# A change to a kernel

A Trainium2 kernel in Tile. Each change is traced through the code before it is run; then its result is given, and at the end why.

## The inputs

From the reference program:

~~~python
D_MODEL = 1024
BATCH = 1
SEQ = 256
DEPTH = 1
HEAD_DIM = 64
ROT_DIM = HEAD_DIM // 4
ROPE_THETA = 500000.0
NORM_EPS = 1e-6
NEG_INF = -1e30
BIG = 1e30
A_HEADS = 8
A_BLOCK = 256
A_TOPK = 3
A_QBLOCK = 64
B_HEADS = 8
B_KV_HEADS = 2
B_GROUP = B_HEADS // B_KV_HEADS
CMP_LEN = 32
CMP_STRIDE = 16
CMP_HIDDEN = 256
SLC_BLOCK = 64
SLC_TOPN = 16
WINDOW = 512
B_QBLOCK = 64
PEER_HEADS = 8
PEER_NKEYS = 128
PEER_N = PEER_NKEYS * PEER_NKEYS
PEER_QDIM = 256
PEER_HALF = PEER_QDIM // 2
PEER_TOPK = 16
PEER_CHUNK = 128
A_WIDTH = A_HEADS * HEAD_DIM
B_WIDTH = B_HEADS * HEAD_DIM
B_KV_WIDTH = B_KV_HEADS * HEAD_DIM
N_BRANCH = 2
IN_COLS = 3 * A_WIDTH + B_WIDTH + 6 * B_KV_WIDTH + 3 * B_HEADS + N_BRANCH * D_MODEL
DEPTH_2 = 2
N_MIXERS = 2
N_CONV_LAYERS = (DEPTH_2 + 1) // 2
N_HGRN_LAYERS = DEPTH_2 // 2
CONV_WIDTH = 31
HGRN_EXPAND = 128
HGRN_HEADS = D_MODEL // HGRN_EXPAND
HGRN_KDIM = HGRN_EXPAND
HGRN_VDIM = D_MODEL // HGRN_HEADS
HGRN_FDIM = HGRN_HEADS * HGRN_KDIM
def setup_inputs(seed=0):
    out = dict(first_inputs(seed))
    for name, value in second_inputs(seed + 1).items():
        if name != "x":
            out[name + "_2"] = value
    for name, value in third_inputs(seed + 2).items():
        if name != "x":
            out[name + "_3"] = value
    return out
def setup_inputs(seed=0):
    import zlib
    import numpy as np
    out = dict(_drawn_inputs(seed))
    spreads = {}
    factors = {'a_q_g': 3.279,
     'a_k_g': 2.7,
     'b_q_g': 2.785,
     'b_kc_g': 4.495,
     'b_ks_g': 3.954,
     'b_kw_g': 3.834,
     'cmp_pos_k': 3.462,
     'cmp_k_b1': 6.951,
     'cmp_k_b2': 22.114,
     'cmp_v_b1': 4.129,
     'sinks_3': 8.0,
     'conv_out_g_3': 11.135,
     'cmp_v_b2': 3.093,
     'attn_out_g_3': 4.841}
    for name, (base, spread) in spreads.items():
        noise = np.random.default_rng([zlib.crc32(name.encode()), seed]).standard_normal(out[name].shape)
        drawn = base * np.exp(spread * noise) if base else spread * noise
        out[name] = __import__('jax').numpy.asarray(drawn.astype(out[name].dtype))
    for name, factor in factors.items():
        out[name] = (out[name] * factor).astype(out[name].dtype)
    return out
~~~

## The kernel

This version passes the check below. Parts that the changes do not touch are left out, as marked.

~~~python
from contextlib import ExitStack, nullcontext
import numpy as np
import concourse.bass as bass
from concourse import mybir
from concourse.masks import make_identity
F32 = mybir.dt.float32
F32R = mybir.dt.float32r
BF16 = mybir.dt.bfloat16
I32 = mybir.dt.int32
U16 = mybir.dt.uint16
U32 = mybir.dt.uint32
AF = mybir.ActivationFunctionType
# ... lines 13 to 15 left out
S = 256
D = 1024
META = 16
SM = S + META
EPS = 1e-6
LEAD = 2
FL = 3
ML = 3
TT = 0
HL = 2
class Core:
    def __init__(self, tc, ctx, a):
# ... lines 28 to 32 left out
        self.last = self.done = None
        self.sm = ctx.enter_context(tc.tile_pool(name="sm", bufs=4))
        self.ps = ctx.enter_context(tc.tile_pool(name="ps", bufs=1, space=PSUM))
# ... lines 36 to 43 left out
        self.raw = ctx.enter_context(self.tc.tile_pool(name="raw", bufs=3))
        self.slots, self.turn, self.early = [], 0, []
# ... lines 46 to 54 left out
        self.wk = ctx.enter_context(self.tc.tile_pool(name="wk", bufs=1))
# ... lines 56 to 59 left out
        return self.wk.tile([128, D], F32, tag="xn", name="xn", bufs=2)
    def acc(self, shape=(128, 512), name="acc"):
        return self.ps.tile(list(shape), F32, tag="acc", bufs=4, name=name)
    def tp(self, shape=(128, 4, 128), dt=F32, name="tp", tag=None):
        if tag is None:
            self.flip ^= 1
            tag = "tp" if self.flip else "tq"
        return self.ps.tile(list(shape), dt, tag=tag, bufs=2, name=name)
    def stream(self, src, pool=False):
        nc = self.nc
        n = src.shape[-1]
        r = self.load(src)
        self.turn = (self.turn + 1) % len(self.slots)
        split = self.slots[self.turn]
        h, l = (split.tile([128, 2048], F32R, tag=x, name=x)[:, :n] for x in ("wh", "wl"))
        eng = nc.gpsimd if pool else nc.vector
        for i in range(2):
            c = slice(i * n // 2, (i + 1) * n // 2)
            nc.scalar.copy(h[:, c], r[:, c])
            with self.tc.issue_after(self.last.ins) if self.last else nullcontext():
                eng.tensor_tensor(l[:, c], r[:, c], h[:, c].bitcast(F32), op=OP.subtract)
        return h, l
    def load(self, src):
        if self.early:
            return self.early.pop(0)
        r = self.raw.tile([128, 2048], F32, tag="raw", name="raw")[:, :src.shape[-1]]
        self.nc.sync.dma_start(r, src)
        return r
    def split(self, hi, lo, src):
        self.nc.scalar.copy(hi, src)
        self.done = self.nc.vector.tensor_tensor(lo, src, hi.bitcast(F32), op=OP.subtract)
# ... lines 91 to 95 left out
    def row(self, name, n=D, src=None, pool=None, tag=None, p=128):
        src = self.a[name] if src is None else src
        t = (pool or self.wk).tile([128, n], F32, tag=tag or f"row{n}", name="row", bufs=1 if pool else self.row_bufs.get(n, 2))[:p]
        self.nc.scalar.dma_start(t, bass.AP(tensor=src.tensor, offset=src.offset, ap=[[0, p], [1, n]]))
        return t
# ... lines 101 to 107 left out
    def rstd(self, parts, n, p=128):
        nc = self.nc
        ss = self.sm.tile([128, 2], F32, tag="ss", name="ss")[:p]
        for i, part in enumerate(parts):
# ... lines 112 to 115 left out
        if len(parts) == 2:
# ... lines 117 to 133 left out
    def post_norm(self, t, acc, g, scale, gn=None):
# ... lines 135 to 141 left out
        if gn is not None:
            self.pre_norm(t, gn)
    def residual(self, t, acc, gn):
# ... lines 145 to 147 left out
        self.pre_norm(t, gn)
    def to_T(self, xn, hi, lo, t, nb, kb0=0, scale=None):
        for h in range(nb // 4):
            pt = self.tp()
# ... lines 152 to 155 left out
            ho, lo_ = hi[:, k, t * 128:(t + 1) * 128], lo[:, k, t * 128:(t + 1) * 128]
# ... lines 157 to 163 left out
    def cols_steps(self, w, done, pool=False):
        N = w.shape[-1] // 4
        m = w.shape[0]
        lead = min(m, 2 if len(self.slots) > 3 else 1)
        for js in [tuple(range(lead))] + [(j,) for j in range(lead, m)]:
            ch = {j: [self.stream(w[j, c], pool and c == 1) for c in range(2)] for j in js}
            for t in range(2):
                for j in js:
                    p = self.acc()[:, :N]
                    ts = slice(t * 128, t * 128 + 128)
                    for c in range(2):
                        h, l = ch[j][c]
                        for b in range(4):
                            k = c * 4 + b
                            n = slice(b * N, b * N + N)
                            self.mm3(p, self.xh[:, k, ts], self.xl[:, k, ts], h[:, n], l[:, n],
                                     k == 0, k == 7)
                        if c == 1:
                            done(j, t, p)
                        yield
    def linear_cols(self, w, done, pool=False):
        for _ in self.cols_steps(w, done, pool):
            pass
    def linear_stat(self, hl, i, ps):
        h, l = (x.rearrange("p (e k m) -> p e k m", e=2, k=8)[:, i] for x in hl)
        n = ps.shape[-1]
        for kb in range(8):
            self.mm3(ps, h[:, kb], l[:, kb], self.xh[:, kb, :n], self.xl[:, kb, :n], kb == 0, kb == 7)
    def lead(self, ch, done):
        for t in range(2):
            ts = slice(t * 128, t * 128 + 128)
            for c, hl in enumerate(ch):
                h, l = (x.rearrange("p (e k m) -> p k e m", e=2, k=8) for x in hl)
                p = self.acc((128, 2, 128))
                for kb in range(8):
                    self.mm3(p, self.xh[:, kb, ts], self.xl[:, kb, ts], h[:, kb], l[:, kb], kb == 0, kb == 7)
                yield done(c, t, p)
    def pair(self, hl, between=lambda: None):
        ps = self.acc((128, 2, S))
        self.linear_stat(hl, 0, ps[:, 0])
        between()
        self.linear_stat(hl, 1, ps[:, 1])
        return ps[:, 0], ps[:, 1]
    def stat_pairs(self, chunk, n, lead=0, row=None):
        last = self.done
        rows = {}
        def done(c, t, p):
            rows[c, t] = r = row(c, t)
            self.nc.scalar.copy(r, p.rearrange("p e m -> p (e m)"))
        def turned(c):
            ps = self.acc((128, 2, S))
            for i in range(2):
                for t in range(2):
                    self.nc.tensor.transpose(ps[:, i, t * 128:t * 128 + 128], rows[c, t][:, i * 128:i * 128 + 128],
                                             self.ident)
            return ps[:, 0], ps[:, 1]
        for i, _ in enumerate(self.lead([chunk(c) for c in range(lead)], done)):
            if i > lead:
                yield turned(i - lead - 1)
        for c in range(lead, n):
            self.last = last if lead and c < lead + 2 else None
            hl = chunk(c)
            if c == lead and lead:
                pair = self.acc((128, 2, S))
                self.linear_stat(hl, 0, pair[:, 0])
                yield turned(lead - 1)
                self.linear_stat(hl, 1, pair[:, 1])
                yield pair[:, 0], pair[:, 1]
            else:
                yield self.pair(hl)
    def linear_rows(self, w, hi, lo, done, tail=3, pool=0):
        nk = w.shape[0]
        acc = [[self.acc(name=f"o{t}{h}") for h in range(2)] for t in range(2)]
        def part(t, c, hl, hs=(0, 1)):
            ts = slice(t * 128, t * 128 + 128)
            for b in range(2):
# ... lines 240 to 246 left out
                for h in hs:
                    mm(acc[t][h], lo[:, k, ts], wv[0][:, h], start=False, stop=sp)
        for c in range(nk - tail):
            hl = self.stream(w[c], c < pool)
            for t in range(2):
                part(t, c, hl)
        last = [self.stream(w[c], c < pool) for c in range(nk - tail, nk)]
        for t in range(2):
            for h in range(2):
                for i, hl in enumerate(last):
                    part(t, nk - tail + i, hl, (h,))
            done(t, acc[t])
NEG = -1e30
def weave(main, side, n):
    for i, _ in enumerate(main):
        for _ in range(n(i)):
            next(side, None)
def head_norm(k, pool, ps, nh, gain, tag, p=128):
    nc = k.nc
    v = ps.rearrange("p (h d) -> p h d", d=64)
    sq = k.xn()[:p, :nh * 64]
    nc.scalar.activation(sq, ps, AF.Square)
    ss = k.sm.tile([128, 8], F32, tag="hss", name="hss")[:p, :nh]
    nc.vector.tensor_reduce(ss, sq.rearrange("p (h d) -> p h d", d=64), axis=AX.X, op=OP.add)
# ... lines 271 to 275 left out
def rope(k, pool, q, nh, cs, sn, p=128):
    nc = k.nc
    a = pool.tile([128, 8, 16], F32, tag="ra", name="ra", bufs=2)[:p, :nh]
    b = pool.tile([128, 8, 16], F32, tag="rb", name="rb", bufs=2)[:p, :nh]
    bc = lambda t, lo, n: t[:, None, lo:lo + n].to_broadcast([p, nh, n])
# ... lines 281 to 284 left out
def attend(k, pool, p, q, segs, v, identb, sink=None):
# ... lines 286 to 290 left out
    ns = [n for _, n, _ in segs(0)]
    off = [sum(ns[:i]) for i in range(len(ns) + 1)]
    nk = off[-1]
    def scores(c):
        hs = heads[c]
        hsl = slice(hs[0], hs[1] + 1, 2)
        ps = k.tp((128, 2, 256))[:p]
        for i, h in enumerate(hs):
# ... lines 299 to 307 left out
        P = pool.tile([128, 2, 256], F32, tag="w2k", name="P", bufs=5)[:p]
        for i, h in enumerate(hs):
# ... lines 310 to 312 left out
    def transposed(c, P):
        pt = k.tp((128, 2, len(ns), p))
        PT = pool.tile([128, 2, 2, 128], F32, tag="PT", name="PT", bufs=2)
        for i in range(2):
            for s, n in enumerate(ns):
                nc.tensor.transpose(pt[:n, i, s, :], P[:, i, off[s]:off[s] + n], k.ident[:p, :p])
        for s0, s1 in ([(0, len(ns))] if min(ns) == max(ns) else [(s, s + 1) for s in range(len(ns))]):
            n = ns[s0]
            if c % 2:
                nc.scalar.copy(PT[:n, :, s0:s1, :p], pt[:n, :, s0:s1])
# ... lines 323 to 325 left out
    def product(c, PT):
        for i, h in enumerate(heads[c]):
            for s, n in enumerate(ns):
# ... lines 329 to 353 left out
class Block1:
    def __init__(self, k, pool):
        self.k, self.pool = k, pool
    def consts(self):
        k, pool, nc, a = self.k, self.pool, self.k.nc, self.k.a
        self.gain = {n: k.row(n, 64, pool=pool, tag="g" + n) for n in
# ... lines 360 to 382 left out
        self.b2 = [k.row(n, 64, pool=pool, tag=n) for n in ("cmp_k_b2", "cmp_v_b2")]
    def tiles(self):
        p = self.pool
        self.qT = {n: p.tile([128, 4, S], F32, name="qT" + n) for n in "ab"}
# ... lines 387 to 396 left out
    def heads_T(self, src, dst, t):
        k = self.k
        pt = k.tp()
        for i in range(4):
            k.nc.tensor.transpose(pt[:, i, :], src[:, i * 128:(i + 1) * 128], k.ident)
        k.nc.scalar.copy(dst[:, :, t * 128:(t + 1) * 128], pt)
# ... lines 403 to 412 left out
    def group(self, j, t, ps):
        k, nc, pool = self.k, self.k.nc, self.pool
        self.flush(1)
        if j == 0:
            self.qk(t, ps, "a_q_g", self.qT["a"])
        elif j == 1:
            self.qk(t, ps, "a_k_g", self.kaT)
        elif j == 2:
            nc.scalar.copy(self.va[:, t], ps)
        elif j == 3:
            self.qk(t, ps, "b_q_g", self.qT["b"])
        elif j == 4:
            cd = pool.tile([128, 4, 2, 64], F32, tag="w2k", name="cd", bufs=5)
            v = ps[:, 0:256].rearrange("p (c d) -> p c d", d=64)
            nc.scalar.copy(cd, v[:, :, None, :].to_broadcast([128, 4, 2, 64]))
            pt = k.tp()
# ... lines 429 to 431 left out
            nc.scalar.copy(self.tT2[0:64, :, o:o + 128], pt[0:64])
            if t == 0:
                nc.scalar.copy(self.tT2[64:128, :, 0:127], pt[64:128, :, 1:128])
            else:
                nc.scalar.copy(self.tT2[64:128, :, 127:255], pt[64:128])
            self.kv2(t, ps[:, 256:384], "b_ks_g", 0)
            nc.scalar.copy(self.vs[:, t], ps[:, 384:512])
        else:
            self.kv2(t, ps[:, 0:128], "b_kw_g", 2)
            nc.scalar.copy(self.vw[:, t], ps[:, 128:256])
# ... lines 442 to 446 left out
    def mgate(self, j, t, ps):
        k, nc = self.k, self.k.nc
        if t == 0:
            self.brow[j] = k.row(None, 512, src=k.a["b_merge"][j * 512:(j + 1) * 512])
        m = self.mg[:, t, j * 512:(j + 1) * 512]
        nc.vector.tensor_tensor(m, ps, self.brow[j], op=OP.add)
        nc.scalar.activation(m, m, AF.Tanh, scale=0.5)
    def compress(self):
        k, nc, pool = self.k, self.k.nc, self.pool
        h1 = pool.tile([128, 2, 2, 30], F32, name="h1")
        b1 = k.row("cmp_b1", 512)
        zs = []
        for kv in range(2):
            X = pool.tile([128, 16, 2, 15], F32, tag="PcT", name="Xc")
            Xs = [pool.tile([128, 16, 30], F32R, tag="w2k", name="Xs", bufs=5) for i in range(2)]
            src = self.tT2[:, kv * 2:kv * 2 + 2, :].rearrange("p g (n j a) -> p j g n a", j=8, a=2)[:, :, :, :, 0]
            for half in range(2):
                jj = slice(half * 8, half * 8 + 8)
                nc.vector.tensor_tensor(
                    X[:, jj], src[:, :, :, half:half + 15],
# ... lines 467 to 469 left out
            for c in range(2):
                wh, wl = (x.rearrange("p (j n) -> p j n", n=256) for x in k.stream(k.a["cmp_w1"][kv, c]))
# ... lines 472 to 479 left out
        for kv in range(2):
            pt = k.tp((128, 2, 30))
            for hb in range(2):
                nc.tensor.transpose(pt[:, hb], zs[kv][:, hb * 128:hb * 128 + 128], k.ident[:30, :30])
            nc.scalar.copy(h1[:, kv], pt)
# ... lines 485 to 502 left out
        pt = k.tp()
        for g in range(2):
            nc.tensor.transpose(pt[:, g, :15], kd[:, g].rearrange("p a d -> p (a d)"), k.ident[:15, :15])
        nc.scalar.copy(self.kcT, pt[:, 0:2, 0:15])
    def attend(self, t, qT, kT, v):
        return attend(self.k, self.pool, 128, lambda h: qT[64 * (h % 2):64 * (h % 2) + 64, h // 2, t * 128:(t + 1) * 128],
# ... lines 509 to 511 left out
    def cmp_scores(self, t):
        k, nc, pool = self.k, self.k.nc, self.pool
        s = pool.tile([128, 8, 15], F32, tag="sc", name="sc", bufs=2)
        for q in range(2):
            ps = k.tp((128, 4, 15))
            r = slice(64 * q, 64 * q + 64)
            for i in range(4):
                nc.tensor.matmul(ps[:, i, :], self.qT["b"][r, i, t * 128:(t + 1) * 128], self.kcT[r, i // 2, :],
# ... lines 520 to 532 left out
    def cmp_out(self, s):
        k, nc, pool = self.k, self.k.nc, self.pool
        PT = pool.tile([15, 8, 128], F32, tag="PcT", name="PcT")
        for q in range(2):
            pt = k.tp()
            for i in range(4):
                nc.tensor.transpose(pt[:15, i, :], s[:, q * 4 + i, :], k.ident)
            nc.scalar.copy(PT[:, q * 4:q * 4 + 4, :], pt[:15])
# ... lines 541 to 544 left out
    def attention(self, t):
        k, nc, pool = self.k, self.k.nc, self.pool
        flat = lambda y: y.rearrange("p h d -> p (h d)")
        o, r = yield from self.attend(t, self.qT["a"], lambda hp: self.kaT[:, hp],
                                      lambda kb, h: self.va[:, kb, h * 64:(h + 1) * 64])
# ... lines 550 to 560 left out
        for b in (1, 2):
            kk, vv = 2 * (b - 1), (self.vs, self.vw)[b - 1]
            steps = self.attend(t, self.qT["b"], lambda hp: self.kT2[:, kk + hp // 2],
                                lambda kb, h: vv[:, kb, (h // 4) * 64:(h // 4) * 64 + 64])
            yield next(steps)
# ... lines 566 to 576 left out
    def merge(self):
        k, nc, pool = self.k, self.k.nc, self.pool
        M = [k.xn() for t in range(2)]
        for h in range(2):
            ch = [k.stream(k.a["w_up_" + n][h, 0]) for n in "ab"]
            for t in range(2):
                ts = slice(t * 128, t * 128 + 128)
                c = slice(h * 512, h * 512 + 512)
                for i, n in enumerate("ab"):
                    ps = k.acc()
                    for b in range(4):
                        yh, yl = self.yT[n]
                        nn = slice(b * 512, b * 512 + 512)
                        k.mm3(ps, yh[:, b, ts], yl[:, b, ts], ch[i][0][:, nn], ch[i][1][:, nn], b == 0, b == 3)
# ... lines 591 to 598 left out
    def run(self):
        k, nc, a, pool = self.k, self.k.nc, self.k.a, self.pool
        g = k.row("norm1_g")
# ... lines 602 to 604 left out
        next(steps)
# ... lines 606 to 608 left out
        for _ in steps:
# ... lines 610 to 616 left out
        weave(self.compress(), mg, lambda i: 4)
        for t in range(2):
            weave(self.attention(t), mg, lambda i: i % 2)
        for _ in mg:
            pass
        self.merge()
        gn = k.row("norm2_g")
        k.linear_rows(a["w_out"], k.xh, k.xl, lambda t, acc: k.residual(t, acc, gn), tail=2)
class Peer:
    AHEAD = 50
# ... lines 627 to 631 left out
    def consts(self):
        k = self.k
        tl = lambda n, sh, dt=F32: self.rp.tile(sh, dt, name=n)
# ... lines 635 to 641 left out
        self.iT = [tl(f"iT{j}", [128, S], BF16) for j in range(2)]
        self.gT = [tl(f"gT{j}", [128, S], BF16) for j in range(3)]
    def top16(self, vals, idx, src, n):
        nc = self.k.nc
        r = self.rp.tile([128, 128], F32, tag="mr", name="mr", bufs=2)[:, :n]
        nc.vector.max(vals[:, 0:8], src)
        nc.vector.max_index(idx[:, 0:8], vals[:, 0:8], src)
        nc.vector.match_replace(r, in_to_replace=vals[:, 0:8], in_values=src, imm_value=-3.0e38)
        nc.vector.max(vals[:, 8:16], r)
        nc.vector.max_index(idx[:, 8:16], vals[:, 8:16], r)
    def routing(self):
        k, nc, pool = self.k, self.k.nc, self.rp
        self.consts()
        for b in range(4):
            qT = pool.tile([128, 4, S], F32, tag="g8", name="qpT", bufs=3)
            parts = []
            for c in range(2):
                hl = k.stream(k.a["peer_wq"][b * 2 + c], pool=b > 0)
                parts += [(hl, i, k.acc((128, S))) for i in range(2)]
            for i, p in enumerate(parts):
                k.linear_stat(*p)
                nc.scalar.copy(qT[:, i], p[2])
            for t in range(2):
                ps = k.tp(tag="tp")
                for i in range(4):
                    nc.tensor.matmul(ps[:, i, :], qT[:, i, t * 128:(t + 1) * 128], self.keys[:, i % 2, :],
                                     start=True, stop=True)
                s = pool.tile([128, 4, 128], F32, tag="oh", name="ssb", bufs=8)
                nc.scalar.copy(s, ps)
                for i in range(4):
                    h = b * 2 + i // 2
                    v, ix = ((self.v1, self.i1), (self.v2, self.i2))[i % 2]
                    self.top16(v[:, t, h], ix[:, t, h], s[:, i], 128)
                yield
        for t in range(2):
            cand = pool.tile([128, 8, 112], F32, tag="g8", name="cand", bufs=3)
            v1, v2 = self.v1[:, t], self.v2[:, t]
            for o, lo, hi, m in ((0, 0, 4, 16), (64, 4, 16, 4)):
                nc.vector.tensor_tensor(
                    cand[:, :, o:o + (hi - lo) * m].rearrange("p h (i j) -> p h i j", j=m),
                    v1[:, :, lo:hi, None].to_broadcast([128, 8, hi - lo, m]),
                    v2[:, :, None, 0:m].to_broadcast([128, 8, hi - lo, m]), op=OP.add)
# ... lines 684 to 716 left out
            for j in range(2):
# ... lines 718 to 728 left out
                pt = k.tp((128, 128), tag="tp")
                nc.tensor.transpose(pt, idx, k.ident)
                nc.scalar.copy(self.iT[j][:, t * 128:(t + 1) * 128], pt)
                yield
            pt = k.tp((128, 128), tag="tp")
            nc.tensor.transpose(pt, g.rearrange("p k h -> p (k h)"), k.ident)
            r = f("res")
            nc.scalar.copy(r, pt)
# ... lines 737 to 742 left out
        for t in range(2):
            n = self.GRP
            for q in range(128 // n):
                c = slice(t * 128 + q * n, t * 128 + q * n + n)
                gt = pool.tile([128, 128, n], F32, tag="g8", name="gt", bufs=3)
                for w in range(n // 8):
                    c = slice(t * 128 + q * n + w * 8, t * 128 + q * n + w * 8 + 8)
                    oh = lambda n_: pool.tile([128, 128, 8], BF16, tag="oh", name=n_, bufs=8)
                    B, E = oh("B"), oh("E")
# ... lines 752 to 754 left out
                    A = [oh(f"A{j}") for j in range(3)]
                    for j in (2, 0, 1):
                        (nc.gpsimd if j == 2 else nc.vector).tensor_tensor(A[j], E, bc(self.gT[j]), op=OP.mult)
                    for z in range(2):
                        ps = k.tp(tag="tp")
# ... lines 760 to 764 left out
                        nc.scalar.copy(gt[:, :, o:o + 4], ps.rearrange("p i n -> p n i"))
                    yield
                nc.scalar.dma_start(self.gd[:, t * (128 // n) + q], gt)
    def up(self):
        k, nc = self.k, self.k.nc
        for c in range(64):
            hl = k.stream(k.a["peer_u"][c], pool=(c < 8 or c % 2 == 1) and c < self.AHEAD // 2)
            for i in range(2):
                ps = k.tp((128, S), tag="tq")
                k.linear_stat(hl, i, ps)
                g = self.pool.tile([128, S], F32, tag="ga", name="ga", bufs=self.AHEAD)
                nc.scalar.activation(g, ps, AF.Gelu_apprx_tanh)
                self.ga[c * 2 + i] = g
            yield
    def down(self, up, gn):
        k, nc, pool = self.k, self.k.nc, self.rp
        acc = [[k.acc(name=f"o{t}{h}") for h in range(2)] for t in range(2)]
        mm = nc.tensor.matmul
        last = []
        def part(e, vs, ws, tiles=(0, 1), hs=(0, 1)):
            st, sp = e == 0, e == 127
            vh, vl = (v[:, e % 2] for v in vs)
            for t in tiles:
                wh, wl = (w[:, t * 128:t * 128 + 128] for w in ws)
                for h in hs:
                    mm(acc[t][h], wh, vh[:, h], start=st, stop=False)
                    mm(acc[t][h], wh, vl[:, h], start=False, stop=False)
                for h in hs:
                    mm(acc[t][h], wl, vh[:, h], start=False, stop=sp)
        for c in range(64):
            if c % 4 == 0:
                G = pool.tile([128, S // self.GRP, 8, self.GRP], F32, tag="g8", name="G", bufs=3)
                nc.scalar.dma_start(G, self.gd[:, :, c * 2:c * 2 + 8, :])
            for _ in range(1 if c else 4):
                next(up, None)
            vs = [x.rearrange("p (e h n) -> p e h n", e=2, h=2) for x in k.stream(k.a["peer_v"][c])]
            ws = []
            for i in range(2):
                e = c * 2 + i
                w = self.ga.pop(e)
                w3 = w.rearrange("p (a b) -> p a b", b=self.GRP)
                nc.vector.tensor_tensor(w3, w3, G[:, :, e % 8, :], op=OP.mult)
                wh = pool.tile([128, S], F32R, tag="wth", name="wth", bufs=5)
                wl = pool.tile([128, S], F32R, tag="wtl", name="wtl", bufs=5)
                k.split(wh, wl, w)
                ws.append((wh, wl))
            if c < 62:
                for i in range(2):
                    part(c * 2 + i, vs, ws[i])
            else:
                last += [(c * 2 + i, vs, ws[i]) for i in range(2)]
        for t in range(2):
            for h in range(2):
                for x in last:
                    part(*x, (t,), (h,))
            k.residual(t, acc[t], gn)
    def run(self):
        up = self.up()
        done = [0]
        def n(i):
            x = i >= 7 if i < 20 else i % 3 == 0
            x = min(x, self.AHEAD // 2 - 4 - done[0])
            done[0] += max(x, 0)
            return max(x, 0)
        with self.k.tc.tile_pool(name="route", bufs=1) as self.rp:
            weave(self.routing(), up, n)
        with ExitStack() as ctx:
            self.rp = ctx.enter_context(self.k.tc.tile_pool(name="down", bufs=1))
            self.k.work(ctx)
            self.down(up, self.k.row(None, src=self.k.a["norm_gains"][0, 0]))
class Block2:
    def __init__(self, k, wc):
        self.k = k
        nc, a = k.nc, k.a
        tl = lambda n, sh, dt=F32: wc.tile(sh, dt, name=n)
        lo = tl("lo", [128, 2, 8])
        nc.scalar.dma_start(lo, a["lb_logits"])
        mx, e, s = tl("lmx", [128, 8]), tl("le", [128, 2, 8]), tl("ls", [128, 8])
        nc.vector.tensor_tensor(mx, lo[:, 0], lo[:, 1], op=OP.max)
        for i in range(2):
            nc.vector.tensor_tensor(lo[:, i], lo[:, i], mx, op=OP.subtract)
        nc.scalar.activation(e, lo, AF.Exp)
        nc.vector.tensor_tensor(s, e[:, 0], e[:, 1], op=OP.add)
# ... lines 848 to 854 left out
    def gain(self, l, i):
        return self.k.row(None, src=self.k.a["norm_gains"][l, i])
    def ffn(self, l, f, gn):
        k, nc = self.k, self.k.nc
        with ExitStack() as ctx:
            pool = k.temp(ctx, "ffn")
            hh = pool.tile([128, 22, S], F32R, name="hh", bufs=1)
            hl = pool.tile([128, 22, S], F32R, name="hl", bufs=1)
            later, lead, last = [], FL, k.done
# ... lines 864 to 869 left out
            def turn(hd, c, ts):
                pt = k.tp((128, 128))
# ... lines 872 to 878 left out
            for _ in k.lead([k.stream(w[c]) for c in range(lead)], act):
                pass
            for c in range(lead, 22):
                k.last = last if lead and c < lead + 2 else None
                hd = hidden(k.pair(k.stream(w[c]), lambda: later and turn(*later.pop())), S)
                k.split(hh[:, c], hl[:, c], hd)
            g2, gn = self.gain(l, 4 * f + 1), k.row(None, src=gn)
            k.linear_rows(k.a["ffn_out"][2 * l + f], hh, hl, lambda t, acc: k.post_norm(t, acc, g2, 0.5, gn))
    def conv(self):
        k, nc, a = self.k, self.k.nc, self.k.a
        with ExitStack() as ctx:
            k.temp(ctx, "cvt")
            pool = ctx.enter_context(k.tc.tile_pool(name="cv", bufs=1))
            tl = lambda n, sh, dt=F32: pool.tile(sh, dt, name=n)
# ... lines 893 to 895 left out
            lng, lnb, bout = (k.row(n) for n in ("conv_ln_g", "conv_ln_b", "conv_b_out"))
# ... lines 897 to 914 left out
            def advance(n):
                while n > 0 and chains:
                    c = chains.pop(0)
                    if next(c, 1) is None:
                        chains.append(c)
                        n -= 1
            pairs = k.stat_pairs(lambda cb: k.stream(a["conv_in"][cb], pool=cb > 2), 8,
                                 0, lambda c, t: xs[t][:, c * 256:c * 256 + 256])
            for cb, (pa, pg) in enumerate(pairs):
# ... lines 924 to 950 left out
            for h in range(2):
                for t in range(2):
                    pt = k.tp()
# ... lines 954 to 957 left out
            for t in range(2):
# ... lines 959 to 962 left out
                z, sq = k.xn(), k.xn()
                x, u, g, b = k.halves(xs[t]), k.halves(z), k.halves(lng), k.halves(lnb)
                nc.scalar.activation(sq, xs[t], AF.Square, bias=nm, accum_out=ss)
# ... lines 966 to 972 left out
                if t == TT:
                    after = k.done
            g3, gn = self.gain(0, 3), self.gain(0, 4)
            def done(t, acc):
# ... lines 977 to 979 left out
                k.post_norm(t, u, g3, 1.0, gn)
            k.last = after
            k.linear_rows(a["conv_out"], k.xh, k.xl, done, tail=2, pool=2)
            k.last = None
    def hgrn(self):
        k, nc, a = self.k, self.k.nc, self.k.a
        with ExitStack() as ctx:
# ... lines 987 to 992 left out
            gh = k.row("hgrn_g_norm", 128)
            kd = [pool.tile([128, 4, S], F32, name=f"kd{i}") for i in range(2)]
            for x in kd:
                with k.tc.issue_after(k.done.ins):
# ... lines 997 to 999 left out
            def qf(hg):
                q, F, kk = (big(n, n) for n in ("q", "F", "kk"))
                for i in range(4):
                    h = hg * 4 + i
                    pq, pf = next(pairs)
# ... lines 1005 to 1013 left out
            def levels(q, F, kk):
# ... lines 1015 to 1018 left out
                for t in range(2):
                    ps = k.tp()
# ... lines 1021 to 1025 left out
                for lv in range(8):
# ... lines 1027 to 1039 left out
                    if m < 128:
                        ps = k.tp((128, 2, 4, 64))
# ... lines 1042 to 1057 left out
                    else:
                        ps = k.tp()
# ... lines 1060 to 1062 left out
                        nc.scalar.copy(sx, ps)
                    yield
            def output(hg, t):
# ... lines 1066 to 1073 left out
                sq, y = (x.rearrange("p (h d) -> p h d", d=128) for x in k.halves(k.xn()))
                nc.scalar.activation(sq, o, AF.Square)
                ss = k.sm.tile([128, 8], F32, tag="hss", name="hss")[:, :4]
                nc.vector.tensor_reduce(ss, sq, axis=AX.X, op=OP.add)
# ... lines 1078 to 1083 left out
            def ig(j, t, p):
                c = slice((j % 2) * 512, (j % 2) * 512 + 512)
                if j < 2:
                    nc.scalar.copy(V[t][:, c], p)
# ... lines 1088 to 1091 left out
            pairs = k.stat_pairs(lambda h: k.stream(a["hgrn_qf"][h]), 8, HL,
                                 lambda c, t: pool.tile([128, 256], F32, tag="lead", name="lead", bufs=HL + 2))
# ... lines 1094 to 1096 left out
            for g1 in qf(1):
                for _ in range(2):
                    next(core, None)
            for _ in core:
# ... lines 1101 to 1104 left out
            weave(k.cols_steps(a["hgrn_ig"], ig), levels(*g1), lambda i: 1)
            g3, gn = self.gain(1, 3), self.gain(1, 4)
# ... lines 1107 to 1109 left out
            k.linear_rows(a["hgrn_out"], k.xh, k.xl, lambda t, acc: k.post_norm(t, acc, g3, 1.0, gn), tail=2)
    def run(self):
        g = self.k.a["norm_gains"]
        self.ffn(0, 0, g[0, 2])
        self.conv()
# ... lines 1115 to 1118 left out
class Block3:
    def __init__(self, k, wc):
        self.k, self.wc = k, wc
        nc, a = k.nc, k.a
        tl = lambda n, sh, dt=F32: wc.tile(sh, dt, name=n)
# ... lines 1124 to 1141 left out
    def pre(self, t, g):
# ... lines 1143 to 1148 left out
        pt = k.tp((128, 8, META))
# ... lines 1150 to 1152 left out
        self.meta_cols(self.mx, k.xx, 0, 8)
# ... lines 1154 to 1157 left out
    def meta_cols(self, mt, xx, k0, k1):
        self.k.nc.scalar.copy(mt[:, k0:k1, 0:META], xx[:, 0, k0:k1, S:])
        self.k.nc.vector.tensor_copy(mt[:, k0:k1, 32:32 + META], xx[:, 1, k0:k1, S:])
    def meta_mm(self, ps, mt, kb, wh, wl, start, stop):
        st = mt[:, kb]
        self.k.nc.tensor.matmul(ps, st, wh, start=start, stop=False)
        self.k.nc.tensor.matmul(ps, st, wl, start=False, stop=stop)
    def meta_sum(self, ps, n):
        k, nc = self.k, self.k.nc
        u = k.tmp.tile([META, 512], F32, tag="msum", name="msum")[:, :n]
        nc.scalar.copy(u, ps[32:32 + META])
        nc.vector.tensor_tensor(u, ps[0:META], u, op=OP.add)
        return u
    def post(self, t, acc, g, gn):
        k, nc = self.k, self.k.nc
        if t < 2:
            return k.post_norm(t, acc, g, 1.0, gn)
        r = k.rstd(acc, D, META)
        for h in range(2):
            c = slice(h * 512, h * 512 + 512)
            nc.vector.scalar_tensor_tensor(acc[h], acc[h], r, g[:META, c], op0=OP.mult, op1=OP.mult)
            nc.vector.tensor_tensor(self.XM[:, c], acc[h], self.XM[:, c], op=OP.add)
        self.pre(t, gn)
    def qkv(self, l, pool, nt):
        k, nc, a = self.k, self.k.nc, self.k.a
        tl = lambda n, sh: pool.tile(sh, F32, name=n)
        self.qT = tl("qT", [128, 4, SM])
        self.kT = tl("kT", [128, 2, SM])
        self.v = tl("v", [128, 3, 128])
        later = []
        def flush(keep=0):
            while len(later) > keep:
                src, n, dst, P = later.pop(0)
                pt = k.tp()
                for i in range(n):
                    nc.tensor.transpose(pt[:, i, :P], src[:, i * 128:(i + 1) * 128], k.ident[:P, :P])
                nc.scalar.copy(dst, pt[:, :n, :P])
        for j, (w, N) in enumerate(((a["w3_q"], 512), (a["w3_kv"], 256))):
            ch = [k.stream(w[l, 0, c]) for c in range(2)]
            for t in (0, 1, 2):
                if t == 2 and j == 0 and nt == 2:
                    continue
                P = self.rows(t)
                p = k.acc()[:64 if t == 2 else 128, :N]
                for kb in range(8):
                    h, lo = (x[:, kb % 4 * N:kb % 4 * N + N] for x in ch[kb // 4])
                    ts = slice(t * 128, t * 128 + 128)
                    if t == 2:
                        self.meta_mm(p, self.mx, kb, h, lo, kb == 0, kb == 7)
                    else:
                        k.mm3(p, k.xh[:, kb, ts], k.xl[:, kb, ts], h, lo, kb == 0, kb == 7)
                if t == 2:
                    p = self.meta_sum(p, N)
                o = t * 128
                if j == 0:
                    q = pool.tile([128, 8, 64], F32, tag="w2k", name="q", bufs=5)[:P]
                    nc.scalar.copy(q, p.rearrange("p (h d) -> p h d", d=64))
                    rope(k, pool, q, 8, self.cs[:P, t], self.sn[:P, t], P)
                    later.append((q.rearrange("p h d -> p (h d)"), 4, self.qT[:, :, o:o + P], P))
                else:
                    q = pool.tile([128, 2, 64], F32, tag="k2", name="k2", bufs=2)[:P]
                    nc.scalar.copy(q, p[:, 0:128].rearrange("p (h d) -> p h d", d=64))
                    nc.scalar.copy(self.v[:P, t], p[:, 128:256])
# ... lines 1221 to 1226 left out
    def attention(self, l, t, sink, g):
        k, nc, pool = self.k, self.k.nc, self.pool
        P = self.rows(t)
# ... lines 1230 to 1234 left out
        o, r = yield from attend(k, pool, P, lambda h: self.qT[64 * (h % 2):64 * (h % 2) + 64, h // 2, t * 128:t * 128 + P],
# ... lines 1236 to 1242 left out
        pt = k.tp()
# ... lines 1244 to 1246 left out
        k.split(self.yy[:, 0, 0:4, c], self.yy[:, 1, 0:4, c], pt[:, :, :P])
    def conv(self, l, nt):
        k, nc, a, pool = self.k, self.k.nc, self.k.a, self.pool
        n, n0 = S + META, S + (META if nt == 3 else 0)
        u = pool.tile([128, 4, n + 2], F32, name="u")
        nc.gpsimd.memset(u[:, :, 0:2], 0.0)
        for cb in range(4):
            hl = k.stream(a["w3_ch"][l, cb])
            pc, ph = k.acc((128, n), "pc"), k.acc((128, n), "ph")
            k.linear_stat(hl, 0, pc)
            k.linear_stat(hl, 1, ph)
            s = k.tmp.tile([128, n], F32, tag="sc", name="sc")
            nc.scalar.copy(s, pc)
# ... lines 1260 to 1263 left out
        for cp in range(2):
            hl = k.stream(a["w3_b"][l, cp])
            for i in range(2):
                cb = cp * 2 + i
                pb = k.acc((128, n0), "pb")
                k.linear_stat(hl, i, pb)
                y = pool.tile([128, n], F32, tag="yc", name="yc", bufs=2)
                w = self.cw[:, cb]
                nc.vector.tensor_scalar(y, u[:, cb, 0:n], w[:, 0:1], None, op0=OP.mult)
                for j in (1, 2):
                    nc.vector.scalar_tensor_tensor(y, u[:, cb, j:j + n], w[:, j:j + 1], y, op0=OP.mult, op1=OP.add)
                z = u[:, cb, :n]
                nc.vector.tensor_tensor(z[:, :S], pb[:, :S], y[:, META:], op=OP.mult)
                if nt == 3:
                    nc.vector.tensor_tensor(z[:, S:], pb[:, S:], y[:, :META], op=OP.mult)
                z2 = zz if cb == 0 else k.tmp.tile([128, n], F32, tag="sc", name="z2")
                nc.scalar.activation(z2[:, :n0], z[:, :n0], AF.Square, scale=512 ** -0.5)
                if cb:
                    nc.gpsimd.tensor_tensor(zz[:, :n0], zz[:, :n0], z2[:, :n0], op=OP.add)
                yield
        yield True
        rb = k.tp((128, n0), name="rb", tag="tq")
        for t in range(nt):
            P = self.rows(t)
            c = slice(t * 128, t * 128 + P)
            sq = k.tp((128, 2))[:P]
            nc.tensor.matmul(sq, zz[:, c], self.ones[:, :2], start=True, stop=True)
            v = k.sm.tile([128, 1], F32, tag="va", name="va")[:P]
            y = k.sm.tile([128, 1], F32, tag="ya", name="ya")[:P]
            nc.vector.tensor_scalar(v, sq[:, 0:1], EPS, None, op0=OP.add)
            nc.gpsimd.tensor_tensor(y, v, k.half[:P, 0:1], op=OP.pow)
            dg = k.tmp.tile([128, n], F32, tag="sc", name="dg")[:P, :P]
            nc.gpsimd.tensor_scalar(dg, k.ident[:P, :P], y, None, op0=OP.mult)
            nc.tensor.matmul(rb[:, c], self.ones[:P], dg, start=True, stop=True)
        yield
        for cb in range(4):
            z = u[:, cb, :n0]
            nc.vector.scalar_tensor_tensor(z, z, self.cg[:, cb:cb + 1], rb, op0=OP.mult, op1=OP.mult)
            k.split(self.yy[:, 0, 4 + cb, :n0], self.yy[:, 1, 4 + cb, :n0], z)
    def out_part(self, chunks, operand, nt, done, before=lambda i: None):
        k = self.k
        mm = k.nc.tensor.matmul
        nk = len(chunks)
        acc = [[k.acc(name=f"o{t}{h}") for h in range(2)] for t in range(2)]
        if nt == 3:
            acc.append([k.tp((64, 512), name=f"om{h}", tag="tp") for h in range(2)])
        def part(t, i, hl):
            x, mt = operand(chunks[i][1])
            for b in range(2):
                st, sp = i == 0 and b == 0, i == nk - 1 and b == 1
                wh, wl = (x.rearrange("p (b h n) -> p b h n", b=2, h=2)[:, b] for x in hl)
                if t == 2:
                    for h in range(2):
                        self.meta_mm(acc[2][h], mt, b, wh[:, h], wl[:, h], st, sp)
                    continue
                xh, xl = (x[:, i, b, t * 128:t * 128 + 128] for i in range(2))
                for h in range(2):
                    mm(acc[t][h], xh, wh[:, h], start=st, stop=False)
                    mm(acc[t][h], xh, wl[:, h], start=False, stop=False)
                for h in range(2):
                    mm(acc[t][h], xl, wh[:, h], start=False, stop=sp)
        tail = 3
        for i in range(nk - tail):
            before(i)
            hl = k.stream(chunks[i][0])
            for t in range(nt):
                part(t, i, hl)
        last = []
        for i in range(nk - tail, nk):
            before(i)
            last.append(k.stream(chunks[i][0]))
        for t in ((2, 0, 1) if nt == 3 else (0, 1)):
            for i, hl in enumerate(last):
                part(t, nk - tail + i, hl)
            done(t, [self.meta_sum(acc[2][h], 512) for h in range(2)] if t == 2 else acc[t])
    def mix(self, l, nt):
        k, nc, a = self.k, self.k.nc, self.k.a
        with ExitStack() as ctx:
# ... lines 1342 to 1344 left out
            self.cg = pool.tile([128, 4], F32, name="cg")
            nc.scalar.dma_start(self.cw, a["conv3_w"][l])
            nc.scalar.dma_start(self.cg, a["conv3_g"][l])
            self.ones = pool.tile([128, 128], F32, name="ones")
            nc.gpsimd.memset(self.ones, 1.0)
            sink = k.row(None, 8, src=a["sinks"][l])
            nc.vector.tensor_scalar(sink, sink, -1.0, None, op0=OP.mult)
            ga = k.row(None, 512, src=a["attn_out_g"][l])
            self.yy = pool.tile([128, 2, 8, SM], F32R, name="yy")
            my = self.meta_tile(pool, "my", 8) if nt == 3 else None
# ... lines 1355 to 1377 stand in the diff
        with ExitStack() as ctx:
            k.temp(ctx, "mlt")
            pool = ctx.enter_context(k.tc.tile_pool(name="ml", bufs=1))
            n0 = S + (META if nt == 3 else 0)
            hidden = {}
            def new(c):
                hidden[c] = [pool.tile([128, 2, 2, SM], F32R, tag="hT", name="hT", bufs=5),
                             self.mh[c % 4] if nt == 3 else None]
                return hidden[c]
            def up(c):
                if c >= 16:
                    return
                hl = k.stream(a["w3_up"][l, c])
                x, mt = new(c)
                parts = [(hl, i, k.tp((128, n0), tag="tq")) for i in range(2)]
                for i, p in enumerate(parts):
                    ps = p[2]
                    k.linear_stat(*p)
                    if later:
                        turn(*later.pop())
                    r = k.tmp.tile([128, n0], F32, tag="rl", name="rl")
                    nc.scalar.activation(r, ps, AF.Relu)
                    nc.vector.tensor_tensor(r, r, r, op=OP.mult)
                    k.split(x[:, 0, i, :n0], x[:, 1, i, :n0], r)
                if nt == 3:
                    self.meta_cols(mt, x, 0, 2)
            later = []
            def turn(r, P, x, c, mt):
                pt = k.tp((128, 2, P))
# ... lines 1407 to 1409 left out
                if P == META:
                    self.meta_cols(mt, x, 0, 2)
            def rows(c, t, p):
                if later:
                    turn(*later.pop())
                P = self.rows(t)
# ... lines 1416 to 1420 left out
            def meta_lead(ch):
                for c, hl in enumerate(ch):
                    h, lo = (x.rearrange("p (e k m) -> p k e m", e=2, k=8) for x in hl)
                    p = k.acc((64, 2, 128))
                    for kb in range(8):
                        self.meta_mm(p, self.mx, kb, h[:, kb], lo[:, kb], kb == 0, kb == 7)
                    rows(c, 2, self.meta_sum(p.rearrange("p e m -> p (e m)"), 256).rearrange("p (e m) -> p e m", e=2))
            if nt == 3:
                self.mh = [self.meta_tile(pool, f"mh{i}", 2) for i in range(4)]
            g2 = k.row(None, src=a["mlp_post_g"][l])
            gn = k.row(None, src=a["mix_pre_g"][1]) if l == 0 else None
            w = a["w3_down"][l]
            ch = [k.stream(a["w3_up"][l, c]) for c in range(ML)]
            if nt == 3:
                meta_lead(ch)
            for _ in k.lead(ch, rows):
                pass
            self.out_part([(w[c], c) for c in range(16)], lambda c: hidden[c], nt, lambda t, acc: self.post(t, acc, g2, gn),
                          lambda c: up(c + ML))
    def run(self):
        self.pre(2, self.k.row(None, src=self.k.a["mix_pre_g"][0]))
        for l in range(2):
            nt = 3 if l == 0 else 2
            self.mix(l, nt)
            self.mlp(l, nt)
def lay_cols(w, n=512):
    K, N = w.shape
    v = w.reshape(K // 512, 4, 128, N // n, n).transpose(3, 0, 2, 1, 4)
    return np.ascontiguousarray(v).reshape(N // n, K // 512, 128, 4 * n)
def lay_rows(w):
    K, N = w.shape
    v = w.reshape(K // 256, 2, 128, N).transpose(0, 2, 1, 3)
    return np.ascontiguousarray(v).reshape(K // 256, 128, 2048)
def lay_stat(w):
    K, N = w.shape
    v = w.reshape(8, 128, N // 256, 2, 128).transpose(2, 1, 3, 0, 4)
    return np.ascontiguousarray(v).reshape(N // 256, 128, 2048)
def layout(i):
# ... lines 1459 to 1481 left out
    a["peer_wq"] = lay_stat(i["peer_wq"][0])
# ... lines 1483 to 1485 left out
    a["norm_gains"] = c(i["norm_gains_2"])
    pairs = lambda w, n: c(np.concatenate(np.split(w.reshape(D, 2, -1, n), 2, 1), 3)).reshape(D, -1)
    a["ffn_in"] = np.stack([lay_stat(pairs(i["ffn_w_in_2"][l, f], 128)) for l in range(2) for f in range(2)])
    a["ffn_out"] = np.stack([lay_rows(i["ffn_w_out_2"][l, f]) for l in range(2) for f in range(2)])
    a["conv_in"] = lay_stat(pairs(i["conv_w_in_2"][0], 128))
# ... lines 1491 to 1498 left out
    a["hgrn_qf"] = lay_stat(pairs(c(w[:, :2048]), 128))
# ... lines 1500 to 1509 left out
    a["w3_q"] = each(lambda l: lay_cols(w[l][:, :512]))
    a["w3_kv"] = each(lambda l: lay_cols(w[l][:, 512:768], 256))
    a["w3_ch"] = each(lambda l: lay_stat(pairs(c(w[l][:, 1280:]), 128)))
# ... lines 1513 to 1557 left out
~~~

## The check

Each version is built for the chip and then run in the instruction-level simulator with its race detector on. The run must end, and the outputs must be finite and agree with the reference within bounds. A version can fail by a data race, a semaphore race, a deadlock, NaN or inf, wrong values, a read of memory that it has not written, or a refusal by the build. The simulator fills memory that was never written with NaN and refuses most reads of bytes that still belong to an earlier tile. Tile gives a tile its slot at its first write; tiles of one tag take their slots in the order in which the code first writes them, while other ready work may be reordered; a deadlock over slots is found when the kernel is built.

## Change 1, to the kernel above

~~~diff
--- before.py
+++ after.py
@@ -1355,23 +1355,23 @@
             flush = self.qkv(l, pool, nt)
             def attention():
                 flush()
-                for t in range(nt):
+                for t in (2, 0, 1)[3 - nt:]:
                     yield from self.attention(l, t, sink, ga)
             side, conv = attention(), self.conv(l, nt)
-            weave(iter(lambda: next(conv), True), side, lambda i: 2)
+            weave(iter(lambda: next(conv, True), True), side, lambda i: 2)
             for _ in side:
                 pass
             def normalised():
                 for _ in conv:
                     pass
+                if nt == 3:
+                    self.meta_cols(my, self.yy, 4, 8)
             if nt == 3:
-                normalised()
-                self.meta_cols(my, self.yy, 4, 8)
                 self.meta_cols(my, self.yy, 0, 4)
             g2, gn = k.row(None, src=a["mix_post_g"][l]), k.row(None, src=a["mlp_pre_g"][l])
             w = a["w3_out"][l]
             yy = lambda c: (self.yy[:, :, 2 * c:2 * c + 2], None if my is None else my[:, 2 * c:2 * c + 2])
-            self.out_part([(w[c], c) for c in ((2, 3, 0, 1) if nt == 3 else (0, 1, 2, 3))], yy, nt, lambda t, acc: self.post(t, acc, g2, gn),
+            self.out_part([(w[c], c) for c in range(4)], yy, nt, lambda t, acc: self.post(t, acc, g2, gn),
                           lambda i: normalised() if i == 1 else None)
     def mlp(self, l, nt):
         k, nc, a = self.k, self.k.nc, self.k.a
~~~

### Trace

1. The diff, in order, all inside `Block3.mix`.
- Attention order becomes `(2, 0, 1)[3 - nt:]`; touches `yy[:, :, 0:4]`, PSUM tags `acc`, `tp`, `tq`.
- `next(conv, True)` gains a default; no buffer.
- `meta_cols(my, self.yy, 4, 8)` moves into `normalised()`; touches `my[:, 4:8]`, `yy[:, :, 4:8, S:]`.
- The early `normalised()` for `nt == 3` is removed; the conv tail now runs in `before(1)` of `out_part`.
- Chunk order for `nt == 3` becomes 0, 1, 2, 3; touches `acc`, `om0`, `om1` (tag `tp`).

2. Tile order. `nt = 3` gives (2, 0, 1); `nt = 2` gives `[1:]` = (0, 1), as before. `flush()` is written ahead of the loop, so `qT`, `kT` and `v` writes precede every trip. Each trip ends in `k.split(self.yy[:, 0, 0:4, c], ...)`, and `for _ in side` drains all three before `meta_cols(my, self.yy, 0, 4)` reads columns 256..271. The lines forming `c` are left out.

3. The default. `conv` yields None four times (cp 0..1, i 0..1), then `yield True`, the sentinel. The iterator stops on the fifth call, so the default is never returned.

4. Order in `out_part` at `l = 0`, `nt = 3`, `nk = 4`, `tail = 3`.
- First loop, `range(1)`: `before(0)` does nothing, `stream(w[0])`, then `part(0,0)`, `part(1,0)`, `part(2,0)`.
- Second loop: i = 1 runs `normalised()`, then streams `w[1]`, `w[2]`, `w[3]`.
- Last loop: t = 2, 0, 1 over chunks 1, 2, 3, each followed by `done`.

5. Is any operand read before its write? Chunk 0 reads `yy` blocks 0:2 and `my[:, 0:2]`; chunk 1 reads blocks 2:4. Both come from step 2 and `meta_cols(my, self.yy, 0, 4)`. Chunks 2 and 3 read blocks 4:8, first in the last loop, after `k.split(self.yy[:, 0, 4 + cb, :n0], ...)` with `n0 = 272` and after the moved `meta_cols`. Each weight `w[c]` stays paired with operand `c`; `st` is i = 0, b = 0 and `sp` is i = 3, b = 1. The values would be right.

6. Tag `tp` slots. `Core.tp` gives `bufs=2` per tag. `out_part` makes `k.tp((64, 512), name=f"om{h}", tag="tp")` for h = 0, 1. `part(2, 0, hl)` calls `self.meta_mm(acc[2][h], ...)` for both h, so both are first written in the first loop and hold both `tp` slots. Their release needs the chunk 1..3 matmuls and `self.meta_sum(acc[2][h], 512)` in `done(2, ...)`.

7. Does the conv tail, now written after that point, ask for a `tp` slot? It makes `rb = k.tp((128, n0), name="rb", tag="tq")`, and for t = 0, 1, 2 `sq = k.tp((128, 2))[:P]` with no tag. An untagged call runs `self.flip ^= 1` and picks `"tp" if self.flip else "tq"`; the tagged `rb` call leaves `flip` alone. Three trips alternate:
- tp, tq, tp: t = 0 and t = 2 need `tp`;
- tq, tp, tq: t = 1 needs `tp`.
Either parity puts at least one `sq` on `tp`. The `tq` ones fit: `rb` takes one slot, and the other turns over after `tensor_scalar(v, sq[:, 0:1], EPS, ...)`.

8. Can the `tp` `sq` get a slot? Tiles of one tag are first written in code order, so `om0` and `om1` come before it. It needs the release of one. That release follows `meta_mm(acc[2][h], mt, ...)` for chunks 2 and 3, which read `my[:, 4:8]`. Those bytes come from the moved `meta_cols`, which reads `yy[:, :, 4:8, S:]`. Those come from `k.split(..., z)` after `scalar_tensor_tensor(z, z, self.cg[:, cb:cb + 1], rb, ...)`, which reads all 272 columns of `rb`. Columns `c` of `rb` come from `matmul(rb[:, c], self.ones[:P], dg, ...)`, with `dg` from `y`, `y` from `v`, `v` from `sq`. The chain returns to the blocked matmul into `sq`: a cycle of data edges plus one slot edge that no reordering breaks.

9. The removed line. `normalised()` under `if nt == 3` put all three `sq` before the first write of `om0` and `om1`; the later call at i = 1 met an exhausted generator. That ordering goes with the line. For `nt = 2` no `om` tiles exist, both `tp` slots are free, and the four `acc` tiles fill `bufs=4` while the conv tail asks for no `acc` tile.

10. Weighing. Steps 2, 3 and 5 close on their lines; no operand, shape or space total is new. The slot cycle of step 8 holds for either `flip` parity and on every schedule, at layer 0. A deadlock over slots is found at build, before any simulation, so the forecast is a deadlock.

Verdict before the run: it deadlocks (chance of passing: 3 in 100).

### Result

The version deadlocked.

~~~text
DeadlockException: Deadlock detected!
Tile row_22953 (needed by I-22954, InstDMACopy from kernel.py::99) is waiting for a slot of tag 'row1024' of pool 'wk' (bufs=3); all of that tag's slots are held by row_22596, row_22598, row_22951.
Tile tp_22656 (needed by I-22657, InstMatmult from kernel.py::1290) is waiting for a slot of tag 'tp' (without tag= or offset=, a tile's tag is its name) of pool 'ps' (bufs=2); all of that tag's slots are held by om0_22604, om1_22605.
Tile wh_22973 (needed by I-22975, InstTensorCopy from kernel.py::78) is waiting for a slot of tag 'wh' (without tag= or offset=, a tile's tag is its name) of pool 'split0' (bufs=3); all of that tag's slots are held by wh_22698, wh_22706, wh_22965.
Tile raw_23387 (needed by I-23388, InstDMACopy from kernel.py::86) is waiting for a slot of tag 'raw' (without tag= or offset=, a tile's tag is its name) of pool 'raw' (bufs=3); all of that tag's slots are held by raw_22971, raw_23271, raw_23347.
Tile wh_23349 (needed by I-23351, InstTensorCopy from kernel.py::78) is waiting for a slot of tag 'wh' (without tag= or offset=, a tile's tag is its name) of pool 'split3' (bufs=1); all of that tag's slots are held by wh_22957.
If the tiles on a line above must be live at the same time, raise bufs= for their tag or give some of them another tag.
  line 1554, in kernel: with _tile.TileContext(nc) as tc:
~~~

## Trying a fix

Steps 6 to 8 found this fault: `tp_22656`, needed by I-22657 at line 1290, is the `sq` kept out by `om0_22604` and `om1_22605`. A repair must keep every `sq` off `tp`; pinning it to `tq` keeps the deferred tail and chunk order.

~~~diff
--- before.py
+++ after.py
@@ -1287,5 +1287,5 @@
             P = self.rows(t)
             c = slice(t * 128, t * 128 + P)
-            sq = k.tp((128, 2))[:P]
+            sq = k.tp((128, 2), tag="tq")[:P]
             nc.tensor.matmul(sq, zz[:, c], self.ones[:, :2], start=True, stop=True)
             v = k.sm.tile([128, 1], F32, tag="va", name="va")[:P]
~~~

The first writes on `tq` become `sq`, `rb`, `sq`, `sq`; `rb` keeps one slot and each `sq` gives back the other after `tensor_scalar(v, ...)`, so the cycle opens. PSUM does not grow. Three fewer toggles of `flip` at layer 0 swap the tags of later untagged tiles; `turn` is first written before the `om` tiles of `mlp`, so either parity should fit. The left-out lines carry the remaining risk, which is small. Chance of passing: 90 in 100.

The patched version passed the check.

The run confirms the cure: with each `sq` on `tq`, the patched version builds and passes; it was not run on a chip. It does not show the tag order or the case of `turn`, which rests partly on left-out lines. "must keep every `sq` off `tp`" is too strong: `normalised()` at `i == 0` would also precede the `om` writes, untested. Given up is the tag alternation of `sq`, in layer 1 too, where `tp` was free.

## Why change 1 failed

`Core.tp` gives `bufs=2` per tag, and a slot frees only after its tile's last access. A tile must therefore not need a slot whose holders wait for that tile's own result. The untagged `sq` line stood in the passing kernel too, protected by the `normalised()` under `if nt == 3`, ahead of `out_part`. The waits of the other tags likely queue behind this cycle.

On a chip. The build stops while the instructions are being ordered, so no program exists and nothing reaches a chip.

The trace in hindsight. Steps 7 and 8 decided it. The message confirms step 6 and leaves the parity unnamed. Step 2 rested on left-out lines for `c` and said so. Step 3 counted four yields without lines 1260 to 1263 of `conv`, which are left out; its conclusion does not depend on the count. The failing version never reached the simulator. The patched version did, with the attention order, the moved `meta_cols` and the chunk order in place, and its pass agrees with what steps 2, 3 and 5 conclude. The trace named no second fault, and the run of the patched version showed none.

To carry over. When a change moves code to a point after long-lived tiles, such as PSUM accumulators, are first written, list every tile that code allocates, resolve untagged or alternating tags by hand, and count free slots per tag. If a tile of the moved code needs a tag whose every slot is held by a tile that cannot be released before a result computed from the new tile exists, the slots form a cycle.
